# A change to a kernel

A Trainium2 kernel in Tile for eight cores. Each change is traced through the code before it is run; then its result is given, and at the end why.

## The inputs

From the reference program:

~~~python
D_MODEL = 1024
BATCH = 1
SEQ = 512
DEPTH = 2
CTX_LEN = 256
GRID_W = 64
HEAD_DIM = 64
D_MIX = D_MODEL
NA_HEADS = D_MIX // (4 * HEAD_DIM)
NA_WIDTH = NA_HEADS * HEAD_DIM
CONV_CH = D_MIX // 4
WA_HEADS = D_MIX // (2 * HEAD_DIM)
WA_KV_HEADS = WA_HEADS // 4
WA_QW = WA_HEADS * HEAD_DIM
WA_KVW = WA_KV_HEADS * HEAD_DIM
NA_WIN_ROWS = 8
NA_WIN_COLS = 16
CONV_WIDTH = 3
WA_WINDOW = 128
WA_BLOCK = 128
FFN_DIM = 4 * D_MODEL
ROPE_BASE = 10000.0
EPS = 1e-6
NEG_INF = -1e30
IN_SPLITS = (NA_WIDTH, NA_WIDTH, NA_WIDTH, CONV_CH, CONV_CH, CONV_CH, WA_QW, WA_KVW, WA_KVW)
IN_OFF = tuple(int(v) for v in np.cumsum((0,) + IN_SPLITS))
IN_WIDTH = IN_OFF[-1]
kernel_name = "hymba_natten_shortconv_swa_prefix_dit"
_drawn_inputs = setup_float32
def setup_float32(seed: int = 0) -> dict:
    key = jax.random.key(0)
    ks = jax.random.split(key, 21)
    f32 = jnp.float32
    def nrm(k, shape, s):
        return jax.random.normal(k, shape, f32) * s
    return {
        "x": nrm(ks[0], (BATCH, SEQ, D_MODEL), 1.0),
        "c": nrm(ks[1], (BATCH, D_MODEL), 1.0),
        "ctx": nrm(ks[2], (BATCH, CTX_LEN, D_MODEL), 1.0),
        "c_ctx": nrm(ks[3], (D_MODEL,), 1.0),
        "w_mod": nrm(ks[4], (DEPTH, D_MODEL, 6 * D_MODEL), 0.5 * D_MODEL ** -0.5),
        "b_mod": nrm(ks[5], (DEPTH, 6 * D_MODEL), 0.02),
        "g_norm1": 1.0 + nrm(ks[6], (DEPTH, D_MODEL), 0.02),
        "g_norm2": 1.0 + nrm(ks[7], (DEPTH, D_MODEL), 0.02),
        "w_in": nrm(ks[8], (DEPTH, D_MODEL, IN_WIDTH), D_MODEL ** -0.5),
        "na_q_gain": 1.0 + nrm(ks[9], (DEPTH, HEAD_DIM), 0.02),
        "na_k_gain": 1.0 + nrm(ks[10], (DEPTH, HEAD_DIM), 0.02),
        "na_rpb": nrm(ks[11], (DEPTH, NA_HEADS, 2 * NA_WIN_ROWS - 1, 2 * NA_WIN_COLS - 1), 0.1),
        "conv_w": nrm(ks[12], (DEPTH, CONV_WIDTH, CONV_CH), CONV_WIDTH ** -0.5),
        "conv_bias": nrm(ks[13], (DEPTH, CONV_CH), 0.02),
        "wa_q_gain": 1.0 + nrm(ks[14], (DEPTH, HEAD_DIM), 0.02),
        "wa_k_gain": 1.0 + nrm(ks[15], (DEPTH, HEAD_DIM), 0.02),
        "wa_sink": nrm(ks[16], (DEPTH, WA_HEADS), 0.5),
        "g_out": 1.0 + nrm(ks[17], (DEPTH, D_MIX), 0.02),
        "w_o": nrm(ks[18], (DEPTH, D_MIX, D_MODEL), D_MIX ** -0.5),
        "w_fc1": nrm(ks[19], (DEPTH, D_MODEL, FFN_DIM), D_MODEL ** -0.5),
        "w_fc2": nrm(ks[20], (DEPTH, FFN_DIM, D_MODEL), FFN_DIM ** -0.5),
    }
def setup_float32(seed=0):
    import zlib
    import numpy as np
    out = dict(_drawn_inputs(seed))
    spreads = {}
    factors = {'g_norm1': 6.416,
     'g_norm2': 4.627,
     'na_q_gain': 8.0,
     'na_k_gain': 8.0,
     'na_rpb': 8.0,
     'conv_bias': 64.0,
     'wa_q_gain': 8.0,
     'wa_k_gain': 8.0,
     'wa_sink': 8.0,
     'g_out': 6.621}
    for name, (base, spread) in spreads.items():
        noise = np.random.default_rng([zlib.crc32(name.encode()), seed]).standard_normal(out[name].shape)
        drawn = base * np.exp(spread * noise) if base else spread * noise
        out[name] = __import__('jax').numpy.asarray(drawn.astype(out[name].dtype))
    for name, factor in factors.items():
        out[name] = (out[name] * factor).astype(out[name].dtype)
    return out
def setup_inputs():
    return {k: jnp.asarray(v).astype(jnp.bfloat16) for k, v in setup_float32(0).items()}
~~~

## The kernel

This version passes the check below. Parts that the changes do not touch are left out, as marked.

~~~python
import numpy as np
import ml_dtypes
import concourse.bass as bass
from concourse import mybir
A = mybir.AluOpType
AF = mybir.ActivationFunctionType
BF = mybir.dt.bfloat16
F32 = mybir.dt.float32
HF = mybir.dt.float16
FR = mybir.dt.float32r
ALL = ("core_a", "core_b", "hbm")
J4 = ("core_a", "core_b")
GROUPS = [list(range(8))]
EPS = 1e-6
NEG = -1e30
T0 = 32
def input_shard_spec():
    return {
        "x": (None, None, ALL),
        "ctx": (None, None, ALL),
        "c": (None, ALL),
        "c_ctx": (ALL,),
# ... lines 23 to 33 left out
def _tables():
# ... lines 35 to 46 left out
    sq = np.zeros((128, 3, 128), np.float32)
# ... lines 48 to 81 left out
    return rope, sq, wm, nm, eh, sel, ind
def run(g):
    for _ in g:
        pass
def chain(*gs):
    for g in gs:
        yield from g
def pipe(gs):
    live = []
    gs = list(gs)
    while gs or live:
        if gs:
            live.insert(0, gs.pop(0))
        for g in list(live):
            try:
                next(g)
            except StopIteration:
                live.remove(g)
        yield
def wait(n):
    for _ in range(n):
        yield
def turns(*gs):
    for g in gs:
        next(g, None)
        yield
class Steps:
    def __init__(self, g):
        self.g = g
    def __iter__(self):
        return self
    def __next__(self):
        return next(self.g)
def weave(main, fill, every, drain=True):
    n = 0
    for _ in main:
        n += 1
        if n % every == 0:
            next(fill, None)
        yield
    if drain:
        yield from fill
def kernel(tc, ins, outs):
    nc = tc.nc
    out = outs[0]
    rope_np, sq_np, wm_np, nm_np, eh_np, sel_np, ind_np = _tables()
    bf = lambda a: np.ascontiguousarray(a).astype(ml_dtypes.bfloat16)
    hf = lambda a: np.ascontiguousarray(a).astype(np.float16)
    cn = np.zeros((128, 584), np.uint16)
    cn[:, 0:384] = hf(sq_np.reshape(128, 384)).view(np.uint16)
# ... lines 132 to 148 left out
    with ExitStack() as es:
        W = es.enter_context(tc.sbuf_pool(name="weights", bufs=1))
        C = es.enter_context(tc.sbuf_pool(name="consts", bufs=1))
        K = es.enter_context(tc.sbuf_pool(name="keep", bufs=1))
        T = es.enter_context(tc.sbuf_pool(name="tmp", bufs=2))
        PS = es.enter_context(tc.psum_pool(name="ps", bufs=1))
        def b1(name="b1"):
            return PS.tile([128, 512], F32, name=name, tag="b1", bufs=4)
        def b2(name="b2"):
            return PS.tile([128, 1024], F32, name=name, tag="b2", bufs=2)
        def warm(n):
            d = b1("warm")
            for _ in range(n):
                nc.tensor.matmul(d[:], lhsT=identb, rhs=cs[:, 0:512], start=True, stop=True)
        ET = mybir.EngineType
        es.enter_context(tc.manual_schedule(engines={ET.PE, ET.SP, ET.Pool, ET.DVE, ET.Activation}))
        dma = nc.sync.dma_start
        cs = C.tile([128, 584], BF, name="cs")
        xin = T.tile([128, 6, 128], BF, name="xin", tag="P", bufs=3)
        v1 = C.tile([16, 128], BF, name="v1")
        v2 = C.tile([20, 128], BF, name="v2")
        nc.gpsimd.memset(v2[:], 0.0)
        adma = nc.scalar.dma_start
        dma(out=xin[:, 2:6], in_=ins["x"][0].rearrange("(t p) c -> p t c", p=128))
# ... lines 173 to 175 left out
        rpb_in = C.tile([22, 31], BF, name="rpb_in")
# ... lines 177 to 179 left out
        v0 = C.tile([2, 128], BF, name="v0")
# ... lines 181 to 186 left out
        wmod = [W.tile([128, 6, 8, 128], BF, name="wmod", tag="wmod") for l in range(2)]
        def load_mod(l, m0, m1):
            dma(out=wmod[l][:, m0:m1].rearrange("p m r c -> p (m r c)"), in_=ins["w_mod"][l][:, 1024 * m0:1024 * m1])
        def fence(ap):
            scr = T.tile([1, 4], ap.dtype, name="scr", tag="scr" + str(ap.dtype), bufs=4)
            dma(out=scr[0:1, 0:1], in_=ap)
        load_mod(0, 0, 2)
        pid_g = nc.gpsimd.partition_id()
        gdma = nc.gpsimd.dma_start
        gdma(out=v1[0:12], in_=ins["b_mod"].rearrange("l (m c) -> (l m) c", m=6)[:, bass.ds(pid_g * 128, 128)])
        gdma(out=v1[12:14], in_=ins["g_norm1"][:, :])
        gdma(out=v1[14:16], in_=ins["g_norm2"][:, :])
        win = [W.tile([128, 8, 10, 64], BF, name=f"win{l}") for l in range(2)]
        wo = [W.tile([128, 4, 2, 128], BF, name=f"wo{l}") for l in range(2)]
        w1 = [W.tile([128, 8, 512], BF, name=f"w1{l}") for l in range(2)]
        w2 = [W.tile([128, 4, 1024], BF, name=f"w2{l}") for l in range(2)]
        def load_win(l, part):
            src = ins["w_in"][l].rearrange("(k p) c -> p k c", p=128)
            na = lambda b, dst: dma(out=win[l][:, :, dst], in_=src[:, :, bass.ds(j_s * 64 + 256 * b, 64)])
            if part == 0:
                dma(out=win[l][:, :, 0], in_=src[:, :, bass.ds(g_s * 64 + 2048, 64)])
                na(1, 1)
                dma(out=win[l][:, :, 4:6].rearrange("p k a c -> p k (a c)"), in_=src[:, :, bass.ds(j_s * 128 + 1536, 128)])
            else:
                na(4, 6)
                na(0, 7)
                na(5, 8)
                na(3, 9)
                na(2, 2)
                dma(out=win[l][:, :, 3], in_=src[:, :, bass.ds(g_s * 64 + 2176, 64)])
        def load_wo(l):
            s = ins["w_o"][l]
            dma(out=wo[l][:, :, 0], in_=s[512:1024].rearrange("(j p) c -> p j c", p=128))
            dma(out=wo[l][64:128, :, 1], in_=s[0:256].rearrange("(j p) c -> p j c", p=64))
            dma(out=wo[l][0:64, :, 1], in_=s[256:512].rearrange("(j p) c -> p j c", p=64))
        def load_ffn(l):
            dma(out=w1[l][:], in_=ins["w_fc1"][l].rearrange("(k p) c -> p k c", p=128))
            dma(out=w2[l][:], in_=ins["w_fc2"][l].rearrange("(k p) c -> p k c", p=128))
        gdma(out=v2[4:6, 0:64], in_=ins["wa_q_gain"][:, :])
        gdma(out=v2[4:6, 64:128], in_=ins["wa_q_gain"][:, :])
        gdma(out=v2[6:8, 64:128], in_=ins["na_k_gain"][:, :])
        gdma(out=v2[6:8, 0:64], in_=ins["wa_k_gain"][:, :])
        gdma(out=v2[8:10, 64:128], in_=ins["na_q_gain"][:, :])
        dma(out=v2[10:16, 0:64], in_=ins["conv_w"].rearrange("l t c -> (l t) c"))
        dma(out=v2[16:18, 0:64], in_=ins["conv_bias"][:, :])
        dma(out=v2[0:2], in_=ins["g_out"][:, bass.ds(j_s * 128 + 512, 128)])
        dma(out=v2[18:20, 0:64], in_=ins["g_out"][:, bass.ds(j_s * 128 + 576, 64)])
        dma(out=v2[2:4, 64:128], in_=ins["g_out"][:, bass.ds(j_s * 64, 64)])
        dma(out=v2[2:4, 0:64], in_=ins["g_out"][:, bass.ds(j_s * 64 + 256, 64)])
        rk = C.tile([128, 2, 512], HF, name="rk")
        rq = C.tile([128, 2, 256], HF, name="rq")
        wm = C.tile([128, 2, 640], BF, name="wm")
        sink_b = C.tile([128, 4], BF, name="sink_b")
        sel_f = T.tile([24, 4, 128], F32, name="sel_f", tag="ms", bufs=2)
        ident, rot, hmean = sqc[:, 0, :], sqc[:, 1, :], sqc[:, 2, :]
        identb = C.tile([128, 128], BF, name="identb")
        nc.vector.tensor_copy(identb[:], ident)
        identb = identb[:]
        offs = C.tile([128, 2], F32, name="offs")
        nc.vector.tensor_copy(offs[:], cs[:, 582:584])
        hmean = C.tile([128, 128], BF, name="hmeanb")
        nc.vector.tensor_copy(hmean[:], sqc[:, 2, :])
        eps_t = C.tile([128, 1], F32, name="eps_t")
        nc.vector.memset(eps_t[:], EPS)
        eps2_t = C.tile([128, 1], F32, name="eps2_t")
        nc.vector.memset(eps2_t[:], EPS * EPS)
        o8e = C.tile([8, 128], FR, name="o8e")
        nc.vector.memset(o8e[:].bitcast(F32), EPS / 1024)
        o8 = C.tile([8, 128], FR, name="o8")
        nc.vector.memset(o8[:].bitcast(F32), 1.0 / 1024)
        ones = C.tile([128, 1], BF, name="ones")
        nc.vector.memset(ones[:], 1.0)
        xT = [K.tile([128, 256], F32, name=f"xT{c}") for c in range(3)]
        for c in range(3):
            pt = PS.tile([128, 512], F32, name="b1", tag="b1", bufs=4)
            ptb = pt[:].bitcast(BF)
            for t in range(2):
                nc.tensor.transpose(ptb[:, t * 128:(t + 1) * 128], xin[:, 2 * c + t], identb)
            nc.vector.tensor_copy(xT[c][:], ptb[:, 0:256])
        pw0 = b1("warm")
        nc.tensor.matmul(pw0[:, 0:2], lhsT=identb, rhs=cs[:, bass.ds(t128, 2)], start=True, stop=True)
        nc.tensor.matmul(pw0[:, 2:4], lhsT=identb, rhs=cs[:, bass.ds(t256, 2)], start=True, stop=True)
        hc = [K.tile([128, 8, 320], HF, name="hc")] * 2
        hx = [K.tile([128, 8, 576], HF, name="hx")] * 2
        ox = [K.tile([128, 8, 512], BF, name="ox")] * 2
        h2b = [K.tile([128, 8, 256], BF, name=f"h2_{c}") for c in range(3)]
        yab = [K.tile([128, 8, 256], BF, name=f"ya_{c}") for c in range(3)]
        oc = yab[0]
        sgh = K.tile([8, 768], FR, name="sgh")
        sgzb = [sgh[:, 256 * c:256 * c + 256] for c in range(3)]
        sgox = K.tile([24, 256], FR, name="sgox")
        sgoc = sgox[:, 0:128]
        mgb = {n: K.tile([128, 8, 2 * n], F32, name=f"mg{n}") for n in (2, 4, 6)}
        s2gb = [K.tile([128, 8, 4], HF, name=f"s2g{l}") for l in range(2)]
# ... lines 281 to 283 left out
        def gather(dst, src, pattern):
            recv = next(sems)
            kw = {"rearrange": pattern} if "S" in pattern.split("->")[0] else {"repeat": pattern}
            inc = cc.remote_dma_broadcast_einops(dst, src, remote_sem=recv, **kw)
            cc.wait_inc(recv, inc, acquire=[dst])
        def square(c):
            sq = T.tile([128, 256], BF, name="sq", tag="sq")
            nc.scalar.activation(sq[:], xT[c][:], AF.Square)
            return sq
        def sums(sq, st):
            ps = b1()
            nc.tensor.matmul(ps[0:1, 0:256], lhsT=ones[:], rhs=sq[:], start=True, stop=True)
            nc.vector.tensor_copy(st, ps[0:1, 0:256])
        def send_stats(chunks, sg):
            n = len(chunks)
            st = T.tile([1, 256], FR, name="st") if n == 1 else T.tile([1, 768], FR, name="st3", tag="ms", bufs=2)
            for i, c in enumerate(chunks):
                sums(square(c), st[:, i * 256:(i + 1) * 256])
            gather(sg, st[:, 0:256 * n], "R p f -> S (R p) f")
            return sg
        def log_ms(sg, i):
            ps = b1()
            nc.tensor.matmul(ps[:, 0:256], lhsT=o8[:], rhs=sg[:, i * 256:(i + 1) * 256], start=True, stop=True)
            r = T.tile([128, 256], F32, name="ln_x", tag="rs_h", bufs=3)
            nc.scalar.activation(r[:], ps[:, 0:256], AF.Ln, bias=eps_t[:])
            return r
        def stats_rs(sg, n):
            res = []
            for i in range(n):
                r = log_ms(sg, i)
                rs = T.tile([128, 256], F32, name="rs_x", tag="rs_h", bufs=3)
                nc.scalar.activation(rs[:], r[:], AF.Exp, scale=-0.5)
                res.append(rs)
            return res
        pv = b1()
        pvb = pv[:].bitcast(BF)
        nc.tensor.transpose(pvb[:, 0:2], v0[:], identb[0:2, 0:2])
        cT = C.tile([128, 2], F32, name="cT")
        nc.vector.tensor_copy(cT[:], pvb[:, 0:2])
        cm = C.tile([128, 2], F32, name="cm")
# ... lines 324 to 327 left out
        silu = C.tile([128, 2], HF, name="silu")
# ... lines 329 to 332 left out
        vT1 = C.tile([128, 16], F32, name="vT1")
        nc.vector.tensor_copy(vT1[:], pvb[:, 0:16])
        mod = [C.tile([128, 6, 2], F32, name=f"mod{l}") for l in range(2)]
        amp = [C.tile([128, 2, 2], F32, name=f"amp{l}") for l in range(2)]
        def modulate(l, lo, hi):
            n = hi - lo
            ps = b1()
            for r in range(8):
                for m in range(n):
                    o = 2 * (r * n + m)
                    nc.tensor.matmul(ps[:, o:o + 2], lhsT=wmod[l][:, lo + m, r], rhs=silu[:], start=True, stop=True)
            yield
            mp = T.tile([128, 8, 12], F32, name="mp", bufs=1)
            nc.vector.tensor_copy(mp[:, :, 0:2 * n], ps[:, 0:16 * n].rearrange("p (r f) -> p r f", r=8))
            mg = mgb[n]
            gather(mg[:], mp[:, :, 0:2 * n], "R p S f -> S p R f")
            yield
            sm = T.tile([128, 6, 2], F32, name="msum")
            nc.vector.tensor_reduce(sm[:, 0:n].rearrange("p m c -> p (m c)"), mg[:].rearrange("p r f -> p f r"), axis=mybir.AxisListType.X, op=A.add)
            nc.vector.tensor_tensor(mod[l][:, lo:hi], sm[:, 0:n], vT1[:, 6 * l + lo:6 * l + hi].unsqueeze(2).to_broadcast([128, n, 2]), A.add)
            for i in range(2):
                if lo <= 3 * i + 1 < hi:
                    nc.vector.tensor_scalar(amp[l][:, i], mod[l][:, 3 * i + 1], 1.0, vT1[:, 12 + 2 * i + l:13 + 2 * i + l], A.add, A.mult)
            if hi == 6:
                s2 = T.tile([128, 2, 2], HF, name="s2")
                nc.vector.tensor_copy(s2[:, 0], mod[l][:, 3])
                nc.vector.tensor_copy(s2[:, 1], mod[l][:, 0])
                gather(s2gb[l][:], s2[:].rearrange("p a b -> p (a b)"), "R p f -> S p R f")
            yield
        def cond(c):
            return 1 if c == 0 else 0
        def make_h(l, c, rs):
            t = T.tile([128, 256], F32, name="hpre", tag="rt1")
            k = cond(c)
            nc.vector.scalar_tensor_tensor(t[:], xT[c][:], amp[l][:, 0, k:k + 1], rs[:], A.mult, A.mult)
            h = T.tile([128, 256], HF, name="hown", bufs=3)
            nc.vector.tensor_scalar(h[:], t[:], mod[l][:, 0, k:k + 1], None, A.add)
            return h
        sg0 = send_stats([1, 2, 0], sgh[:])
        m0 = modulate(0, 0, 2)
        next(m0)
        next(m0)
        nbias = C.tile([128, 2, 2, 768], BF, name="nbias")
        prp = b1()
        prpb = prp[:].bitcast(BF)
        nc.tensor.transpose(prpb[0:31, 0:22], rpb_in[:], identb[0:22, 0:22])
        rpbT = C.tile([128, 22], BF, name="rpbT")
        nc.vector.memset(rpbT[:], 0.0)
        nc.vector.tensor_copy(rpbT[0:31], prpb[0:31, 0:22])
        tz = T.tile([128, 2, 12, 64], BF, name="tz", tag="ms", bufs=2)
        tzp = [b2("tz"), b2("tz")]
        def tz_mm(g):
            ps = tzp[g // 2][:, 512 * (g % 2):512 * (g % 2) + 352]
            nc.tensor.matmul(ps, lhsT=identb, rhs=nm[:, 16 * g:16 * g + 16].unsqueeze(2).to_broadcast([128, 16, 22]), start=True, stop=False)
            for kk in range(16):
                kc = 16 * g + kk
                for a in range(2):
                    nc.tensor.matmul(ps[64 * a:64 * a + 64, kk * 22:kk * 22 + 22], lhsT=eh[:, 63 - kc:127 - kc], rhs=rpbT[:], start=False, stop=(kk == 15))
        def tz_add(g):
            ps = tzp[g // 2][:, 512 * (g % 2):512 * (g % 2) + 352]
            for a in range(2):
                h_ = slice(64 * a, 64 * a + 64)
                dst, src = tz[h_, :, a:a + 11, 16 * g:16 * g + 16], ps[h_, :].rearrange("p (k l s) -> p l s k", k=16, l=2)
                if g != 2:
                    nc.scalar.copy(dst, src)
                else:
                    nc.vector.tensor_copy(dst, src)
        tz_mm(0)
        rs0 = stats_rs(sg0, 3)
        pv2 = b1()
        pv2b = pv2[:].bitcast(BF)
        nc.tensor.transpose(pv2b[:, 0:20], v2[:], identb[0:20, 0:20])
        tz_mm(1)
        tz_mm(2)
        warm(5)
        run(m0)
        run(m0)
        fence(sg0[0:1, 0:1].bitcast(F32))
        load_win(0, 0)
        for l in range(1):
            nc.gpsimd.memset(hc[l][:, :, T0 - 1:T0], 0.0)
            nc.gpsimd.memset(hc[l][:, :, T0 + 256:T0 + 257], 0.0)
            nc.gpsimd.memset(hx[l][:, :, T0 - 1:T0], 0.0)
            nc.gpsimd.memset(hx[l][:, :, T0 + 512:T0 + 513], 0.0)
        def send_h1(l, c, rs):
            h = make_h(l, c, rs)
            dst = hc[l][:, :, T0:T0 + 256] if c == 0 else hx[l][:, :, T0 + 256 * (c - 1):T0 + 256 * c]
            gather(dst, h[:], "R p f -> S p R f")
        for i, c in enumerate((1, 2, 0)):
            send_h1(0, c, rs0[i])
        fence(hx[0][0:1, 0, T0:T0 + 1])
        dma(out=rk[:], in_=rope_d[0].rearrange("a p t -> p a t"))
        load_win(0, 1)
        dma(out=rq[:], in_=rope_d[1].rearrange("a p t -> p a t")[:, :, bass.ds(p_s * 256, 256)])
        dma(out=wm[:], in_=wm_d[bass.ds(p_s, 1)].rearrange("o q i k -> (o q) i k"))
        dma(out=sink_b[:], in_=ins["wa_sink"].rearrange("l h -> (l h)").partition_broadcast(128))
        fence(hc[0][0:1, 0, T0:T0 + 1])
        dma(out=sel_f[:], in_=sel_d[:, :, :, :].rearrange("r a g c -> r (a g) c"))
        load_mod(0, 2, 6)
        load_wo(0)
        load_ffn(0)
        vT2 = C.tile([128, 20], F32, name="vT2")
        nc.vector.tensor_copy(vT2[:], pv2b[:, 0:20])
        nc.vector.tensor_scalar(vT2[:, 4:6], vT2[:, 4:6], -0.125, None, A.mult)
        nc.vector.tensor_scalar(vT2[:, 8:10], vT2[:, 8:10], -0.125, None, A.mult)
        for g in range(3):
            tz_add(g)
        def bias_table():
            tz_mm(3)
            tz_add(3)
            for l in range(2):
                for i in range(2):
                    nc.gpsimd.memset(nbias[:, l, i, 0:256], 0.0)
                    nc.gpsimd.tensor_copy(nbias[:, l, i, 256:768], tz[:, l, 3 - 2 * i:11 - 2 * i, :].rearrange("p s k -> p (s k)"))
        kTc = [K.tile([128, 256], HF, name="kTc")] * 2
        kTx = [K.tile([128, 512], HF, name="kTx")] * 2
        vc = [K.tile([128, 2, 128], HF, name="vc")] * 2
        vx = [K.tile([128, 4, 128], HF, name="vx")] * 2
        def blk(l, k, t):
            return win[l][:, k, 2 * t:2 * t + 2].rearrange("p a c -> p (a c)")
        def proj(l, t, rhs_of, n, tile=b1):
            ps = tile()
            for k in range(8):
                nc.tensor.matmul(ps[:, 0:n], lhsT=blk(l, k, t), rhs=rhs_of(k), start=(k == 0), stop=(k == 7))
            return ps
        def head_sq(ps, n, p0=0):
            sq = T.tile([128, 256], BF, name="sqh")
            nc.scalar.activation(sq[p0:128, 0:n], ps[p0:128, 0:n], AF.Square)
            return sq
        def head_norm(sq, n, p0=0):
            rows = slice(p0, 128)
            pm = b1()
            nc.tensor.matmul(pm[rows, 0:n], lhsT=hmean[rows, p0:128], rhs=sq[rows, 0:n], start=True, stop=True)
            r = T.tile([128, 256], F32, name="rs_h", tag="rs_h", bufs=3)
            nc.scalar.activation(r[rows, 0:n], pm[rows, 0:n], AF.Ln, bias=eps_t[rows])
            nc.scalar.activation(r[rows, 0:n], r[rows, 0:n], AF.Exp, scale=-0.5)
            return r
        def scaled(dst, ps, gain, r, n, p0=0):
            nc.vector.scalar_tensor_tensor(dst, ps[p0:128, 0:n], gain, r[p0:128, 0:n], A.mult, A.mult)
        def rope(qn, tab, dsts):
            pr = b1()
            nc.tensor.matmul(pr[:, 0:256], lhsT=rot, rhs=qn[:], start=True, stop=True)
            t1 = T.tile([128, 256], F32, name="rt1", tag="rt1")
            nc.vector.tensor_tensor(t1[:], qn[:], tab[:, 0], A.mult)
            t2 = T.tile([128, 256], F32, name="rt2", bufs=1)
            nc.vector.tensor_tensor(t2[:], pr[:, 0:256], tab[:, 1], A.mult)
            for dst, p0, pn in dsts:
                nc.vector.tensor_tensor(dst, t1[p0:p0 + pn], t2[p0:p0 + pn], A.add)
        def kgen(l, c):
            h, base = (hc[l], T0) if c == 0 else (hx[l], T0 + 256 * (c - 1))
            ps = proj(l, 0, lambda k: h[:, k, base:base + 256], 256, b2 if c == 2 else b1)
            sq = head_sq(ps, 256)
            yield
            r = head_norm(sq, 256)
            gain = vT2[:, 6 + l:7 + l]
            if c == 0:
                scaled(kTc[l][:], ps, gain, r, 256)
            else:
                qn = T.tile([128, 256], HF, name="qn")
                scaled(qn[:], ps, gain, r, 256)
                yield
                rope(qn, rk[:, :, 256 * (c - 1):256 * c], [(kTx[l][:, 256 * (c - 1):256 * c], 0, 128)])
        def vgen(l, c):
            h, base = (hc[l], T0) if c == 0 else (hx[l], T0 + 256 * (c - 1))
            pv_ = b1()
            for t in range(2):
                for k in range(8):
                    nc.tensor.matmul(pv_[:, 128 * t:128 * t + 128], lhsT=h[:, k, base + 128 * t:base + 128 * t + 128], rhs=blk(l, k, 1), start=(k == 0), stop=(k == 7))
            dst = vc[l][:, 0:2] if c == 0 else vx[l][:, 2 * (c - 1):2 * c]
            yield
            nc.scalar.copy(dst, pv_[:, 0:256].rearrange("p (t c) -> p t c", t=2))
            yield
        def mixbufs():
            return {"op": T.tile([128, 512], BF, name="op"), "sq": T.tile([128, 256], BF, name="sqo", bufs=1), "sqw": T.tile([64, 2, 256], BF, name="sqw", bufs=1)}
        def qargs(l, is_x):
            return (256, hx[l], t256) if is_x else (128, hc[l], t128)
        def qwgen(l, is_x, res):
            n, h, off = qargs(l, is_x)
            qw = T.tile([64, 2, 256], HF, name="qw")
            res["qw"] = qw
            ps = proj(l, 2, lambda k: h[:, k, bass.ds(off + T0, n)], n, b2)
            sq = head_sq(ps, n)
            yield
            r = head_norm(sq, n)
            gain = vT2[:, 4 + l:5 + l]
            if is_x:
                qn = T.tile([128, 256], HF, name="qn")
                scaled(qn[:], ps, gain, r, 256)
                yield
                rope(qn, rq, [(qw[:, 0, :], 0, 64), (qw[:, 1, :], 64, 64)])
            else:
                for hh in range(2):
                    s = slice(64 * hh, 64 * hh + 64)
                    nc.vector.scalar_tensor_tensor(qw[:, hh, 0:n], ps[s, 0:n], gain[s], r[s, 0:n], A.mult, A.mult)
        def qngen(l, is_x, res):
            n, h, off = qargs(l, is_x)
            ps4 = proj(l, 3, lambda k: h[:, k, bass.ds(off + T0, n)], n, b2)
            sq = head_sq(ps4, n, 64)
            cb = T.tile([64, 256], HF, name="cb", bufs=2)
            nc.scalar.copy(cb[:, 0:n], ps4[0:64, 0:n])
            res["cb"] = cb
            yield
            r4 = head_norm(sq, n, 64)
            qn = T.tile([128, 256], HF, name="qna")
            res["qn"] = qn
            scaled(qn[64:128, 0:n], ps4, vT2[64:128, 8 + l:9 + l], r4, n, 64)
        def convgen(l, is_x, res):
            n, h, off = qargs(l, is_x)
            ps5 = proj(l, 4, lambda k: h[:, k, bass.ds(off + (T0 - 1), n + 2)], n + 2)
            cx = T.tile([128, 258], F32, name="cx", tag="cx", bufs=1)
            hi = slice(0, 64)
            op, sqo = res["op"], res["sq"]
            yield
            nc.scalar.copy(cx[hi, 0:n + 2], ps5[64:128, 0:n + 2])
            yield
            u = T.tile([128, 258], F32, name="cu", bufs=1)
            nc.vector.tensor_tensor(u[hi, 0:n + 2], ps5[hi, 0:n + 2], cx[hi, 0:n + 2], A.mult)
            yield
            y = T.tile([128, 256], F32, name="cy", bufs=1)
            yt = T.tile([128, 258], F32, name="cyt", tag="cx", bufs=1)
            cw = lambda t: vT2[hi, 10 + 3 * l + t:11 + 3 * l + t]
            nc.gpsimd.tensor_scalar(y[hi, 0:n], u[hi, 0:n], cw(0), vT2[hi, 16 + l:17 + l], A.mult, A.add)
            for t in (1, 2):
                nc.gpsimd.tensor_scalar(yt[hi, 0:n], u[hi, t:t + n], cw(t), None, A.mult)
                nc.gpsimd.tensor_tensor(y[hi, 0:n], y[hi, 0:n], yt[hi, 0:n], A.add)
            nc.gpsimd.tensor_tensor(y[hi, 0:n], res["cb"][:, 0:n], y[hi, 0:n], A.mult)
            yield
            nc.gpsimd.tensor_tensor(sqo[hi, 0:n], y[hi, 0:n], y[hi, 0:n], A.mult)
            nc.gpsimd.tensor_scalar(op[hi, n:2 * n], y[hi, 0:n], vT2[hi, 2 + l:3 + l], None, A.mult)
            yield
        def attention(l, is_x, res):
            ni = 2 if is_x else 1
            nq = 128 * ni
            kW = 5 if is_x else 2
            kN = 6 if is_x else 2
            qw, qn, op, sqo = res["qw"], res["qn"], res["op"], res["sq"]
            ptw = T.tile([128, 5, 2, 256], HF, name="ptw", tag="ptw", bufs=1)
            ptn = T.tile([128, 6, 256], HF, name="ptn", bufs=1)
            wr, nr = slice(0, 64), slice(64, 128)
            blocks = [("n", 0, i) for i in range(ni)] + [("w", h, i) for i in range(ni) for h in range(2)]
            nb = len(blocks)
            Ss, Ms, Ps, Rs = {}, {}, {}, {}
            def scores(b):
                kind, h, i = blocks[b]
                S = b2() if is_x else b1("S")
                qs = slice(128 * i, 128 * i + 128)
                if kind == "n":
                    lq = qn[nr, qs]
                    nc.tensor.matmul(S[:, 0:256], lhsT=lq, rhs=kTc[l][nr, :], start=True, stop=True)
                    if is_x:
                        nc.tensor.matmul(S[:, 256:512], lhsT=lq, rhs=kTx[l][nr, 0:256], start=True, stop=True)
                        nc.tensor.matmul(S[:, 512:768], lhsT=lq, rhs=kTx[l][nr, 256:512], start=True, stop=True)
                else:
                    lq = qw[:, h, qs]
                    nc.tensor.matmul(S[:, 0:256], lhsT=lq, rhs=kTc[l][wr, :], start=True, stop=True)
                    if is_x:
                        nc.tensor.matmul(S[:, 256:512], lhsT=lq, rhs=kTx[l][wr, bass.ds(t128, 256)], start=True, stop=True)
                        nc.tensor.matmul(S[:, 512:640], lhsT=lq, rhs=kTx[l][wr, bass.ds(t128 + 256, 128)], start=True, stop=True)
                Ss[b] = S
            def nkeys(b):
                return 128 * (kN if blocks[b][0] == "n" else kW)
            def exps(b):
                kind, h, i = blocks[b]
                nk = nkeys(b)
                mask = nbias[:, l, i, 0:nk] if kind == "n" else wm[:, i, 0:nk]
                sink_ap = sink[:, 2 * l + h:2 * l + h + 1] if kind == "w" else None
                ms = T.tile([128, 776], F32, name="ms", tag="ms", bufs=2)
                m = T.tile([128, 1], F32, name="m", bufs=4)
                if kind == "w":
                    nc.vector.tensor_copy(ms[:, nk:nk + 1], sink_ap)
                nc.vector.tensor_tensor_reduce(out=ms[:, 0:nk], in0=Ss[b][:, 0:nk], in1=mask, scale=1.0,
                                               scalar=sink_ap if kind == "w" else 3.0e38, op0=A.add, op1=A.min, accum_out=m[:])
                n = nk + 1 if kind == "w" else nk
                P = T.tile([128, 776], HF, name="P", tag="P", bufs=3)
                s = T.tile([128, 1], F32, name="ssum", bufs=4)
                nc.scalar.activation(P[:, 0:n], ms[:, 0:n], AF.Exp, bias=m[:], scale=-1.0, accum_out=s[:])
                Ps[b], Rs[b] = P, s
            def norms(b):
                nk = nkeys(b)
                rc = T.tile([128, 1], F32, name="rcp", bufs=4)
                nc.vector.reciprocal(rc[:], Rs[b][:])
                nc.vector.tensor_scalar(Ps[b][:, 0:nk], Ps[b][:, 0:nk], rc[:], None, A.mult)
            def transposes(b):
                pt = b1("pt")
                ptb = pt[:].bitcast(HF)
                for kt in range(nkeys(b) // 128):
                    nc.tensor.transpose(ptb[:, 128 * kt:128 * kt + 128], Ps[b][:, 128 * kt:128 * kt + 128], ident)
                return ptb[:, 0:nkeys(b)].rearrange("p (k q) -> p k q", q=128)
            def evac(b, pt):
                kind, h, i = blocks[b]
                qs = slice(128 * i, 128 * i + 128)
                if kind == "n":
                    nc.scalar.copy(ptn[:, 0:kN, qs], pt)
                elif b >= nb - 2:
                    nc.vector.tensor_copy(ptw[:, 0:kW, h, qs], pt)
                else:
                    nc.scalar.copy(ptw[:, 0:kW, h, qs], pt)
            def pvna():
                po = b1("po")
                for kt in range(kN):
                    lv = vc[l][:, kt, 0:64] if kt < 2 else vx[l][:, kt - 2, 0:64]
                    nc.tensor.matmul(po[64:128, 0:nq], lhsT=lv, rhs=ptn[:, kt, 0:nq], start=(kt == 0), stop=(kt == kN - 1))
                return po
            def pvna_out(po):
                nc.vector.tensor_scalar(op[64:128, nq:2 * nq], po[64:128, 0:nq], vT2[64:128, 2 + l:3 + l], None, A.mult)
                nc.scalar.activation(sqo[64:128, 0:nq], po[64:128, 0:nq], AF.Square)
            def pvwa(i):
                pw = b1("pw")
                pwv = pw[0:64, 0:256].rearrange("p (h q) -> p h q", h=2)
                qs = slice(128 * i, 128 * i + 128)
                for kt in range(kW):
                    if kt < 2:
                        lv = vc[l][:, kt, 64:128]
                    else:
                        lv = vx[l][:, bass.ds(p_t + (kt - 2), 1), 64:128].rearrange("p o c -> p (o c)")
                    nc.tensor.matmul(pwv, lhsT=lv, rhs=ptw[:, kt, :, qs], start=(kt == 0), stop=(kt == kW - 1))
                return pwv, qs
            def pvwa_out(pwv, qs):
                nc.scalar.activation(res["sqw"][:, :, qs], pwv, AF.Square)
                for h in range(2):
                    g_ = vT2[0:64, l:l + 1] if h == 0 else vT2[0:64, 18 + l:19 + l]
                    if h == 0 or qs.stop < nq:
                        nc.vector.tensor_scalar(op[64 * h:64 * h + 64, qs], pwv[:, h], g_, None, A.mult)
                    else:
                        nc.scalar.activation(op[64 * h:64 * h + 64, qs], pwv[:, h], AF.Copy, scale=g_)
            lag = 3 if is_x else 4
            pv = {ni + lag: (pvna, pvna_out, ())}
            for i in range(ni):
                pv[nb + lag - ni + 1 + i] = (pvwa, pvwa_out, (i,))
            pend = None
            for k in range(nb + lag + 1):
                pt = transposes(k - lag) if 0 <= k - lag < nb else None
                if k == 0:
                    scores(0)
                if 0 <= k - 1 < nb:
                    exps(k - 1)
                if k + 1 < nb:
                    scores(k + 1)
                now = None
                if k in pv:
                    now = pv[k][1], pv[k][0](*pv[k][2])
                if 0 <= k - 2 < nb:
                    norms(k - 2)
                if pt is not None:
                    evac(k - lag, pt)
                if pend:
                    pend[0](*(pend[1] if isinstance(pend[1], tuple) else (pend[1],)))
                if k == nb + lag - 1:
                    send_nc(l, is_x, res)
                pend = now
                yield
            if pend:
                pend[0](*(pend[1] if isinstance(pend[1], tuple) else (pend[1],)))
        def send_nc(l, is_x, res):
            n = 256 if is_x else 128
            dst = ox[l] if is_x else oc
            gather(dst[:, :, n:2 * n], res["op"][:, n:2 * n], "R p f -> S p R f")
        def mixgen(l, is_x, res):
            n = 256 if is_x else 128
            dst = ox[l] if is_x else oc
            ps = b1()
            nc.tensor.matmul(ps[0:3, 0:n], lhsT=ind[:, 1], rhs=res["sq"][:, 0:n], start=True, stop=False)
            for h in range(2):
                nc.tensor.matmul(ps[0:3, 0:n], lhsT=ind[0:64, 0], rhs=res["sqw"][:, h, 0:n], start=False, stop=(h == 1))
            gather(dst[:, :, 0:n], res["op"][:, 0:n], "R p f -> S p R f")
            st = T.tile([3, 256], FR, name="sto", tag="sto", bufs=1)
            nc.vector.tensor_copy(st[:, 0:n], ps[0:3, 0:n])
            sg = sgox if is_x else sgoc
            gather(sg[:], st[:, 0:n], "R p f -> S (R p) f")
            yield
        def wogen(l, c):
# ... lines 704 to 711 left out
            lr = T.tile([128, 512], F32, name="lnr", tag="ms", bufs=2)
            rt = T.tile([128, 2, 256], HF, name="rso", tag="rso", bufs=2)
# ... lines 714 to 717 left out
            on = [T.tile([128, 4, 256], HF, name="on", bufs=2) for _ in range(2)]
            yield
            def scale(t):
                if c:
                    src = ox[l][:].rearrange("p (j h) f -> p j h f", h=2)[:, :, c - 1, t * n:t * n + n]
                    nc.vector.tensor_tensor(on[t][:], src, rt[:, t].unsqueeze(1).to_broadcast([128, 4, 256]), A.mult)
                else:
                    src = oc[:].rearrange("p (j h) f -> p j h f", h=2)
                    for hf in range(2):
                        o = 128 * hf
                        nc.vector.tensor_tensor(on[t][:, :, o:o + n], src[:, :, hf, t * n:t * n + n], rt[:, t, o:o + n].unsqueeze(1).to_broadcast([128, 4, n]), A.mult)
# ... lines 729 to 738 left out
            z = T.tile([128, 256], BF, name="z", tag="z")
# ... lines 740 to 744 left out
            st = T.tile([1, 256], FR, name="st")
# ... lines 746 to 750 left out
        def late(l, c):
            k = cond(c)
            r = log_ms(sgz[c], 0)
            inv[l, c] = T.tile([128, 256], BF, name="inv")
            nc.scalar.activation(inv[l, c][:], r[:], AF.Exp, scale=0.5, bias=offs[:, k:k + 1])
            rs2[l, c] = T.tile([128, 256], F32, name="rs2", bufs=3)
            nc.scalar.activation(rs2[l, c][:], r[:], AF.Exp, scale=-1.0)
        b1r = [C.tile([128, 512], HF, name=f"b1r{l}") for l in range(2)]
        for l in range(2):
            nc.gpsimd.memset(b1r[l][:], 0.0)
        def ffn_bias(l):
            s2g = s2gb[l]
# ... lines 763 to 766 left out
            bs = T.tile([128, 8], HF, name="bs", bufs=1)
# ... lines 768 to 776 left out
        def ffn(l, c):
            hh = h2[l, c]
            hm = T.tile([128, 4, 256], BF, name="hm", bufs=1)
            def fc1(ps, m, bias):
                up = ps[:, 256 * (m % 2):256 * (m % 2) + 256] if m < 2 else ps[:, 0:256]
                col = slice(128 * m, 128 * m + 128)
                if not bias:
                    for k in range(8):
                        nc.tensor.matmul(up, lhsT=w1[l][:, k, col], rhs=hh[:, k], start=(k == 0), stop=False)
                else:
                    nc.tensor.matmul(up, lhsT=b1r[l][:, col], rhs=inv[l, c][:], start=False, stop=True)
            def act(ps, m0, m1):
                n = 256 * (m1 - m0)
                rl = T.tile([128, 512], BF, name="rl", bufs=1)
                nc.scalar.activation(rl[:, 0:n], ps[:, 0:n], AF.Relu)
                nc.vector.scalar_tensor_tensor(hm[:, m0:m1].rearrange("p a b -> p (a b)"), ps[:, 0:n], 0.0, rl[:, 0:n], A.max, A.mult)
            ua, ub = b2("up"), b2("up")
            fc1(ua, 0, False)
# ... lines 795 to 811 left out
            y = T.tile([128, 8, 256], BF, name="ypart", bufs=1)
            if (l, c) == (1, 2):
                ya[l, c] = yab[c]
                for th in range(2):
                    ts = slice(128 * th, 128 * th + 128)
                    dn = [b1("dn"), b1("dn")]
                    def fc2h(m, ks):
                        for k in ks:
                            nc.tensor.matmul(dn[m // 4][:, 128 * (m % 4):128 * (m % 4) + 128], lhsT=w2[l][:, k, 128 * m:128 * m + 128], rhs=hm[:, k, ts], start=(k == 2), stop=(k == 3))
                    if th == 0:
                        fc2h(0, (2, 0, 1))
# ... lines 823 to 838 left out
            def fc2(m, ks):
                if m // 2 not in tiles:
                    tiles[m // 2] = b1("dn")
                d = tiles[m // 2][:, 256 * (m % 2):256 * (m % 2) + 256]
                for k in ks:
                    nc.tensor.matmul(d, lhsT=w2[l][:, k, 128 * m:128 * m + 128], rhs=hm[:, k], start=(k == 2), stop=(k == 3))
            fc2(0, (2, 0, 1))
            fc2(2, (2, 0, 1))
# ... lines 847 to 862 left out
        def ffn_out(l, c):
            if l == 1:
                fin = hx[0][:].rearrange("p a b -> p (a b)")[:, 2048 * (c - 1):2048 * c].bitcast(BF).rearrange("p (t r c) -> p t r c", t=2, r=8)
                for t in range(2):
                    xt = T.tile([128, 128], BF, name="xt", tag="sq")
# ... lines 868 to 880 left out
            t = T.tile([128, 256], F32, name="hpre", tag="rt1")
# ... lines 882 to 886 left out
            st = T.tile([1, 256], FR, name="st")
# ... lines 888 to 893 left out
        cg = C.tile([128, 1], F32, name="cg")
        cxa = []
        def ctx_pre():
            nc.vector.tensor_tensor(cg[:], mod[0][:, 5, 1:2], amp[1][:, 0, 1:2], A.mult)
            cxa.append(T.tile([128, 256], F32, name="rt2", bufs=1))
            nc.gpsimd.tensor_scalar(cxa[0][:], xT[0][:], amp[1][:, 0, 1:2], None, A.mult)
        def ctx_send():
            ps = b1()
            for r in range(8):
                nc.tensor.matmul(ps[:, 0:256], lhsT=identb, rhs=ya[0, 0][:, r], start=(r == 0), stop=(r == 7))
            t = T.tile([128, 256], F32, name="hpre", tag="rt1")
            nc.vector.tensor_tensor(t[:], ps[:, 0:256], rs2[0, 0][:], A.mult)
            z = T.tile([128, 256], HF, name="hown", bufs=3)
# ... lines 907 to 912 left out
            st = T.tile([1, 256], FR, name="st")
# ... lines 914 to 917 left out
        def kv_bias():
            ps = b1()
            for k in range(8):
                nc.tensor.matmul(ps[0:2, 0:256], lhsT=s2gb[1][:, k, 2:4], rhs=win[1][:, k, 0:4].rearrange("p a c -> p (a c)"), start=(k == 0), stop=(k == 7))
            nc.vector.tensor_copy(kvr[0:2, 0:256], ps[0:2, 0:256])
        civ = []
        def ctx_k():
# ... lines 925 to 929 left out
            iv = T.tile([128, 256], HF, name="hown", bufs=3)
# ... lines 931 to 939 left out
            rk_ = T.tile([128, 256], F32, name="rs_h", tag="rs_h", bufs=3)
# ... lines 941 to 944 left out
        def ctx_v():
# ... lines 946 to 949 left out
            rc = T.tile([128, 2], F32, name="rcol")
            nc.scalar.activation(rc[:], pc[:, 0:4].rearrange("p (t o) -> p t o", o=2)[:, :, 0], AF.Ln, bias=eps_t[:])
            nc.scalar.activation(rc[:], rc[:], AF.Exp, scale=-0.5)
            pv_ = b1()
            for t in range(2):
                for k in range(8):
                    nc.tensor.matmul(pv_[:, 128 * t:128 * t + 128], lhsT=h[:, k, T0 + 128 * t:T0 + 128 * t + 128], rhs=blk(1, k, 1), start=(k == 0), stop=False)
                nc.tensor.matmul(pv_[:, 128 * t:128 * t + 128], lhsT=iv[:, 128 * t:128 * t + 128], rhs=kvr[:, 128:256], start=False, stop=True)
            yield
            for t in range(2):
                nc.scalar.activation(vc[1][:, t], pv_[:, 128 * t:128 * t + 128], AF.Copy, scale=rc[:, t:t + 1])
            yield
        dgt = C.tile([128, 128], HF, name="dgt")
        identf = C.tile([128, 128], F32, name="identf")
        nc.gpsimd.tensor_copy(identf[:], sqc[:, 0, :])
        rcol, xtok, sgz = {}, {}, {}
        def finprep(c):
            xtok[c] = T.tile([128, 2, 128], F32, name="xtok", tag="rt1")
            pt = b1("pt")
            for t in range(2):
                nc.tensor.transpose(pt[:, 128 * t:128 * t + 128], xT[c][:, 128 * t:128 * t + 128], identf[:])
            nc.vector.tensor_copy(xtok[c][:].rearrange("p t c -> p (t c)"), pt[:, 0:256])
            pc = b1("pc")
            for t in range(2):
                nc.tensor.matmul(pc[:, 2 * t:2 * t + 2], lhsT=sgz[c][:, 128 * t:128 * t + 128], rhs=o8[:, 0:2], start=True, stop=True)
            rcol[c] = T.tile([128, 2], F32, name="rcol")
            nc.scalar.activation(rcol[c][:], pc[:, 0:4].rearrange("p (t o) -> p t o", o=2)[:, :, 0], AF.Ln, bias=eps_t[:])
            nc.scalar.activation(rcol[c][:], rcol[c][:], AF.Exp, scale=-1.0)
            yield
        def once(f, *a):
            f(*a)
            yield
        sel = C.tile([24, 4, 128], FR, name="sel")
        sink = C.tile([128, 4], F32, name="sink")
        nc.gpsimd.tensor_scalar(sink[:], sink_b[:], -1.0, None, A.mult)
        xq, cq = mixbufs(), {}
        def seq(*items):
            for gs in items:
                for g in gs:
                    step(g)
                yield
        def step(g, n=1):
            for _ in range(n):
                next(g, None)
        k1, k2, k0, v1_, v2_, v0_ = kgen(0, 1), kgen(0, 2), kgen(0, 0), vgen(0, 1), vgen(0, 2), vgen(0, 0)
        qw, qn, cv = qwgen(0, True, xq), qngen(0, True, xq), convgen(0, True, xq)
        run(turns(k1, k2, k1, once(bias_table), k0, k2, k1, qw, k0, k2, qw, qn, qw, qn, cv))
        mg0 = modulate(0, 2, 6)
        run(weave(attention(0, True, xq), seq((v1_, cv), (v0_, v1_, cv), (v2_, v0_, cv), (v2_, cv), (), (), (mg0,), (mg0,)), 1))
        nc.vector.tensor_copy(sel[:], sel_f[:])
        def mixer(l, between):
            mix = mixgen(l, True, xq)
            next(mix)
            between()
            if l:
                warm(9)
            a, b, fb = wogen(l, 1), wogen(l, 2), ffn_bias(l)
            step(a)
            step(b)
            warm(4)
            step(a, 2)
            step(b)
            step(a)
            step(fb)
            step(a)
            step(b)
            step(fb)
            step(b)
            return b
        cpj = Steps(pipe([qwgen(0, False, cq), qngen(0, False, cq), convgen(0, False, cq)]))
        def between0():
            step(mg0)
            cq.update(mixbufs())
            step(cpj, 4)
        wb = mixer(0, between0)
        catt = Steps(attention(0, False, cq))
        l02, l12 = once(late, 0, 2), once(late, 1, 2)
        run(weave(ffn(0, 1), seq((wb, catt), (catt,), (catt, cpj), (catt, cpj), (catt, cpj), (catt, cpj), (catt,), (catt, l02)), 1))
        run(chain(catt, cpj))
        fence(inv[0, 1][0:1, 0:1])
        load_mod(1, 0, 3)
# ... lines 1031 to 1036 left out
        m1 = modulate(1, 0, 6)
        run(weave(ffn(0, 2), seq((cmix, m1), (m1,), (), (cwo, cwo), (f1, cwo, f1, cwo), (cwo,), (f1,), (m1,)), 1))
        ctx_pre()
        run(weave(ffn(0, 0), seq((f1,), (f2, f2), (f2,), (), (), (f2,)), 1))
        xq = mixbufs()
        nc.vector.tensor_scalar(dgt[:], identf[:], mod[1][:, 5, 0:1], None, A.mult)
        k1, k2, v1_, v2_ = kgen(1, 1), kgen(1, 2), vgen(1, 1), vgen(1, 2)
        qw, qn, ck, cv = qwgen(1, True, xq), qngen(1, True, xq), ctx_k(), convgen(1, True, xq)
        step(k1)
        kv_bias()
        run(turns(k2, k1, f0, k2, qw, f0, v1_, f0, k1, qw, qn, v1_, k2, qw, qn, v2_, ck, v2_, cv, ck, ck))
        fence(kTc[1][0:1, 0:1])
        load_wo(1)
        load_ffn(1)
        pv = ctx_v()
        run(weave(attention(1, True, xq), seq((cv, pv), (cv, pv), (cv,), (cv,)), 1))
        wb = mixer(1, lambda: None)
        run(weave(ffn(1, 1), chain(once(step, wb), wait(1), finprep(1), finprep(2), wait(1), l12), 1))
        o1, o2 = ffn_out(1, 1), ffn_out(1, 2)
        run(weave(ffn(1, 2), seq((), (), (), (o1,), (o1,), (), ()), 1))
        run(o1)
        warm(2)
        step(o2)
        warm(2)
        step(o2)
~~~

## The check

Each version is built for the chip and then run in the instruction-level simulator with its race detector on. The run must end, and the outputs must be finite and agree with the reference within bounds. A version can fail by a data race, a semaphore race, a deadlock, NaN or inf, wrong values, a read of memory that it has not written, or a refusal by the build. The simulator fills memory that was never written with NaN and refuses most reads of bytes that still belong to an earlier tile. Tile gives a tile its slot at its first write; tiles of one tag take their slots in the order in which the code first writes them, while other ready work may be reordered; a deadlock over slots is found when the kernel is built.

## Change 1, to the kernel above

~~~diff
--- before.py
+++ after.py
@@ -440,10 +440,11 @@
         def bias_table():
             tz_mm(3)
             tz_add(3)
-            for l in range(2):
-                for i in range(2):
-                    nc.gpsimd.memset(nbias[:, l, i, 0:256], 0.0)
-                    nc.gpsimd.tensor_copy(nbias[:, l, i, 256:768], tz[:, l, 3 - 2 * i:11 - 2 * i, :].rearrange("p s k -> p (s k)"))
+            layer_table(0)
+        def layer_table(l):
+            for i in range(2):
+                nc.gpsimd.memset(nbias[:, l, i, 0:256], 0.0)
+                nc.gpsimd.tensor_copy(nbias[:, l, i, 256:768], tz[:, l, 3 - 2 * i:11 - 2 * i, :].rearrange("p s k -> p (s k)"))
         kTc = [K.tile([128, 256], HF, name="kTc")] * 2
         kTx = [K.tile([128, 512], HF, name="kTx")] * 2
         vc = [K.tile([128, 2, 128], HF, name="vc")] * 2
@@ -528,11 +529,11 @@
             n, h, off = qargs(l, is_x)
             ps4 = proj(l, 3, lambda k: h[:, k, bass.ds(off + T0, n)], n, b2)
             sq = head_sq(ps4, n, 64)
+            yield
+            r4 = head_norm(sq, n, 64)
             cb = T.tile([64, 256], HF, name="cb", bufs=2)
             nc.scalar.copy(cb[:, 0:n], ps4[0:64, 0:n])
             res["cb"] = cb
-            yield
-            r4 = head_norm(sq, n, 64)
             qn = T.tile([128, 256], HF, name="qna")
             res["qn"] = qn
             scaled(qn[64:128, 0:n], ps4, vT2[64:128, 8 + l:9 + l], r4, n, 64)
@@ -560,7 +561,7 @@
             nc.gpsimd.tensor_tensor(sqo[hi, 0:n], y[hi, 0:n], y[hi, 0:n], A.mult)
             nc.gpsimd.tensor_scalar(op[hi, n:2 * n], y[hi, 0:n], vT2[hi, 2 + l:3 + l], None, A.mult)
             yield
-        def attention(l, is_x, res):
+        def attention(l, is_x, res, mid=None):
             ni = 2 if is_x else 1
             nq = 128 * ni
             kW = 5 if is_x else 2
@@ -666,6 +667,8 @@
                     scores(0)
                 if 0 <= k - 1 < nb:
                     exps(k - 1)
+                if k == 1 and mid:
+                    mid()
                 if k + 1 < nb:
                     scores(k + 1)
                 now = None
@@ -980,8 +983,6 @@
             f(*a)
             yield
         sel = C.tile([24, 4, 128], FR, name="sel")
-        sink = C.tile([128, 4], F32, name="sink")
-        nc.gpsimd.tensor_scalar(sink[:], sink_b[:], -1.0, None, A.mult)
         xq, cq = mixbufs(), {}
         def seq(*items):
             for gs in items:
@@ -993,9 +994,12 @@
                 next(g, None)
         k1, k2, k0, v1_, v2_, v0_ = kgen(0, 1), kgen(0, 2), kgen(0, 0), vgen(0, 1), vgen(0, 2), vgen(0, 0)
         qw, qn, cv = qwgen(0, True, xq), qngen(0, True, xq), convgen(0, True, xq)
-        run(turns(k1, k2, k1, once(bias_table), k0, k2, k1, qw, k0, k2, qw, qn, qw, qn, cv))
+        run(turns(k1, k2, k1, once(bias_table), k0, k2, k1, qw, k0, k2, qw, qn, qn, cv))
+        sink = C.tile([128, 4], F32, name="sink")
+        nc.gpsimd.tensor_scalar(sink[:], sink_b[:], -1.0, None, A.mult)
         mg0 = modulate(0, 2, 6)
-        run(weave(attention(0, True, xq), seq((v1_, cv), (v0_, v1_, cv), (v2_, v0_, cv), (v2_, cv), (), (), (mg0,), (mg0,)), 1))
+        run(weave(attention(0, True, xq, lambda: step(qw)), seq((v1_, cv), (v0_, v1_, cv), (v2_, v0_, cv), (v2_, cv), (), (), (mg0,), (mg0,)), 1))
+        layer_table(1)
         nc.vector.tensor_copy(sel[:], sel_f[:])
         def mixer(l, between):
             mix = mixgen(l, True, xq)
~~~

### Trace

1. The diff, hunk by hunk.
 - `bias_table` now calls `layer_table(0)`. The new `layer_table(l)` writes `nbias[:, l]` from `tz` (pool `T`, tag "ms", `bufs=2`).
 - `qngen`: the copy into `cb` (tag "cb", 2 slots) moves behind the `yield` and `head_norm`. It reads `ps4` (a `b2` tile).
 - `attention` gains `mid=None`, called at `k == 1` between `exps(0)` and `scores(2)`.
 - The `sink` tile and its Pool op move below the `turns` run.
 - `turns` loses the third `qw`. Layer 0's x attention gets `lambda: step(qw)`.
 - `layer_table(1)` is placed after that attention, before `nc.vector.tensor_copy(sel[:], sel_f[:])`.

2. Is `cb` written under that name before it is read? `convgen` reads `res["cb"]` in its fourth step. In layer 0, `turns` ends `qw, qn, qn, cv`, so the second `qn` step sets `cb` before `cv` starts. In `pipe` for the context, `qn` takes its second step in round 3 and `cv` its fourth in round 6. In layer 1 both `qn` entries of the `turns` list stand before `cv`. All three users are served.

3. Is the moved copy legal and ordered? It is a ScalarE read of PSUM into SBUF, rows 0 to 63 of `ps4`. `scaled` reads rows 64 to 127 on VectorE. The rows are different quadrants, which the Trainium skill's PSUM page says may be accessed together, and `ps4` stays live until both have read it. On ScalarE the copy follows the Ln and Exp of `head_norm`, whose input `sq` was computed one step earlier. This closes.

4. Does `qw` get its rope before `scores` reads it? `qwgen` has `yield` after `head_sq`, then `yield` after `scaled`, then `rope`. Two `turns` entries leave only `rope`. With `ni = 2`, blocks are n0, n1, w(0,0), w(1,0), w(0,1), w(1,1). At k = 0 the code writes `scores(0)` and `scores(1)`, both "n", reading `qn`. At k = 1 come `exps(0)`, `mid()`, then `scores(2)`, the first "w" block. `res["qw"]` was set in the first step, so the lookup at the attention's start finds the tile. `rope` writes both halves of `qw` before the first read.

5. Does `rope` inside the attention find a `b1` slot? The four `b1` tiles before its `pr` are the `qw` norm, the `qn` norm, `ps5` of `cv`, and `pv_` of `v1_`. `pr` needs a free slot, and the only reader of the `qw` norm, the Ln, is written far earlier. `rt1` (2 slots) and `rt2` (1 slot) have had their earlier users finish in `k2`'s rope. No cycle here.

6. Is `sink` ready? Its Pool op reads `sink_b`, filled by an earlier DMA, and stands before the attention. Its first reader is `exps(2)` at k = 3. Closed by code order.

7. Is `nbias[:, 1]` written before use? It is read only by `attention(1, True, ...)`, long after `layer_table(1)`. The context attention of layer 0 uses `nbias[:, 0]`. The slices are as before: for i = 1, `tz[:, 1, 1:9]`, for i = 0, `tz[:, 1, 3:11]`, 8 by 64 = 512 elements each. Values agree. What remains is how long `tz` must live.

8. Who holds tag "ms"? It has two slots. The first writes in code order are:
 - `st3`, in `send_stats([1, 2, 0], ...)`, last read by its gather;
 - `sel_f`, by `dma(out=sel_f[:], in_=sel_d...)`;
 - `tz`, by `tz_add(0)`;
 - the attention's `ms` tiles, from `exps(0)` on.
 `st3` takes one slot, `sel_f` the other, and `tz` takes `st3`'s slot once the gather is done.

9. When are they released? `sel_f` has its last reader in `nc.vector.tensor_copy(sel[:], sel_f[:])`, after the whole attention, in both versions. So before the change the attention ran its `ms` tiles through one slot only, the one `tz` gave up after `bias_table`. After the change `tz` is also read by `layer_table(1)`, after the whole attention. During the attention both "ms" slots are therefore held.

10. Run the first trips. k = 0: `scores(0)`, `scores(1)`; then fill item 1 steps `v1_` and `cv` (the `cx` copy). k = 1: `exps(0)` is an "n" block, so its first write of `ms` is `tensor_tensor_reduce(out=ms[:, 0:768], ...)` on VectorE. It needs an "ms" slot: either `sel_f` or `tz` must be released first.

11. Can `sel_f` go first? Its reader is a VectorE copy written after every `exps`. The line `tc.manual_schedule(engines={ET.PE, ET.SP, ET.Pool, ET.DVE, ET.Activation})` names all five engines, which indicates each engine keeps the order written. VectorE would have to pass `exps(0)` to reach the copy, so this path is closed.

12. Can `tz` go first? Its last readers are the two Pool `tensor_copy` calls of `layer_table(1)`. Ahead of them on Pool stand the conv ops of `cv`, starting with `nc.gpsimd.tensor_scalar(y[hi, 0:n], u[hi, 0:n], ...)`. `u` is written on VectorE in `cv`'s third step, in fill item 2, after k = 1's `exps(0)`. So `exps(0)` waits for `tz`'s release, `tz`'s release waits for `layer_table(1)`, that waits for the conv ops on Pool, those wait for `u`, and `u` stands behind `exps(0)` on VectorE. The cycle is closed with printed lines only.

13. Could reordering dissolve it? If Pool or VectorE were free to take ready work, `layer_table(1)`, needing only `tz`, or the `sel` copy, needing only the DMA, could run early. With all five engines under the manual schedule that freedom does not appear to exist. The meaning of that call is the one uncertain point.

14. Weighing. The `cb`, `sink`, rope and `nbias` index changes all close. The lifetime of `tz` does not: with `sel_f` in one "ms" slot and `tz` now in the other until after the attention, the first `ms` tile has no slot, and both releases stand behind it. This is met on every schedule that keeps written order, and before any value is produced. The forecast is a deadlock over slots, found when the kernel is built.

Verdict before the run: it deadlocks (chance of passing: 5 in 100).

### Result

The version deadlocked.

~~~text
concourse.bass_interp.DeadlockException: Deadlock detected!
Tile ms_672 (needed by I-674, InstCustomDveAnt from kernel.py::604) is waiting for a slot of tag 'ms' (without tag= or offset=, a tile's tag is its name) of pool 'tmp' (bufs=2); all of that tag's slots are held by sel_f_163, tz_281.
If the tiles on a line above must be live at the same time, raise bufs= for their tag or give some of them another tag.
Core 0, ins I-677, InstActivation from kernel.py::609 deadlocked waiting for instruction I-674, InstCustomDveAnt from kernel.py::604 to complete in instruction I-677
Core 0, ins I-681, InstTensorTensor from kernel.py::477 deadlocked waiting for instruction I-674, InstCustomDveAnt from kernel.py::604 to start in instruction I-681
Core 0, ins I-683, InstTensorTensor from kernel.py::479 deadlocked waiting for instruction I-681, InstTensorTensor from kernel.py::477 to start in instruction I-683
Core 0, ins I-684, InstTensorTensor from kernel.py::481 deadlocked waiting for instruction I-681, InstTensorTensor from kernel.py::477 to complete in instruction I-684
Core 0, ins I-684, InstTensorTensor from kernel.py::481 deadlocked waiting for instruction I-683, InstTensorTensor from kernel.py::479 to complete in instruction I-684
Core 0, ins I-685, InstTensorTensor from kernel.py::481 deadlocked waiting for instruction I-681, InstTensorTensor from kernel.py::477 to complete in instruction I-685
Core 0, ins I-685, InstTensorTensor from kernel.py::481 deadlocked waiting for instruction I-683, InstTensorTensor from kernel.py::479 to complete in instruction I-685
Core 0, ins I-685, InstTensorTensor from kernel.py::481 deadlocked waiting for instruction I-684, InstTensorTensor from kernel.py::481 to start in instruction I-685
Core 0, ins I-687, InstMatmult from kernel.py::588 deadlocked waiting for instruction I-684, InstTensorTensor from kernel.py::481 to complete in instruction I-687
Core 0, ins I-688, InstMatmult from kernel.py::590 dea
~~~

## Trying a fix

Steps 9 to 12 found it: ms_672, needed by I-674, is the first attention tile, and sel_f_163 and tz_281 hold tag 'ms' (bufs=2). The repair must free one slot before the attention; moving the sel copy does so and keeps layer_table(1) deferred.

~~~diff
--- before.py
+++ after.py
@@ -998,8 +998,8 @@
         sink = C.tile([128, 4], F32, name="sink")
         nc.gpsimd.tensor_scalar(sink[:], sink_b[:], -1.0, None, A.mult)
+        nc.vector.tensor_copy(sel[:], sel_f[:])
         mg0 = modulate(0, 2, 6)
         run(weave(attention(0, True, xq, lambda: step(qw)), seq((v1_, cv), (v0_, v1_, cv), (v2_, v0_, cv), (v2_, cv), (), (), (mg0,), (mg0,)), 1))
         layer_table(1)
-        nc.vector.tensor_copy(sel[:], sel_f[:])
         def mixer(l, between):
             mix = mixgen(l, True, xq)
~~~

The sel copy now precedes exps(0) on VectorE and needs only its DMA, so sel_f yields its slot. The attention again runs on one 'ms' slot, as the passing version did, while tz keeps the other until layer_table(1). VectorE now waits for that DMA sooner, but the DMA needs nothing from the attention. No tile is added. The rope inside the attention, hidden so far, is the remaining risk; its b1 slots work out. Chance of passing: 90 in 100.

The patched version passed the check.

The run confirms that the `sel` copy, placed before the attention, cures the deadlock; the patched version was not run on a chip. "The repair must free one slot before the attention" is too strong: another tag would also supply a slot. The patch gives up freedom on VectorE, which waits for the `sel_f` DMA before `exps(0)`. Moving `layer_table(1)` before the attention instead was not tried.

## Why change 1 failed

The rule that decides is slot lifetime: a pool tile holds its slot until its last use, and the build stops when the next tile of a full tag can get none. Before the change, `tz` was last read inside `bias_table`, so the attention had one "ms" slot although `sel_f` stayed live. With the `sel` copy moved ahead it has one again, now the slot of `sel_f`.

On a chip. The build stops while the instructions are being ordered, so no program exists and nothing reaches a chip.

The trace in hindsight. The forecast was right, and by the true cause. Steps 9 to 12 decided it, and they hold.

Step 13 left open whether an engine might take later work first. The message settles it for VectorE: I-681 waits for I-674 "to start". The Pool link in step 12 does not appear in the printed part of the message and rests on the code. No step that carries the finding used left-out lines. The trace named no second fault, and the patched version passed with the `cb`, `sink`, rope and `layer_table(1)` changes kept.

To carry over. When a change moves the last read of a pool tile past other code, list every tile sharing its tag that still has a use to come there, and check for each tile of that tag first written in between that a slot remains, or that at least one release waits for that write in no way, be it through an engine's written order, through data or through another slot.
